# A change to a kernel

A Trainium2 kernel in Tile. Each change is traced through the code before it is run; then its result is given, and at the end why.

## The reference

~~~python
import jax, jax.numpy as jnp
from jax import lax
import numpy as np
D_MODEL = 1024
BATCH = 1
SEQ = 2048
DEPTH = 1
LRU_HEADS = 16
LRU_HEAD_DIM = 64
D_LRU = LRU_HEADS * LRU_HEAD_DIM
SC_GROUPS = 8
SC_GROUP_DIM = 64
D_SC = SC_GROUPS * SC_GROUP_DIM
D_MIX = D_LRU + D_SC
D_IN = 2 * D_LRU + 3 * D_SC
LRU_CONV_WIDTH = 4
SC_CONV_WIDTH = 3
RG_C = 8.0
D_FF = 3 * D_MODEL
FFN_CONV_WIDTH = 3
EPS = 1e-6
kernel_name = "hymba_style_rglru_shortconv_convffn"
def rms_norm(x, g):
    xf = x.astype(jnp.float32)
    y = xf * lax.rsqrt(jnp.mean(xf * xf, axis=-1, keepdims=True) + EPS)
    return (y * g.astype(jnp.float32)).astype(x.dtype)
def causal_dwconv(x, w):
    k_width = w.shape[0]
    s = x.shape[1]
    xp = jnp.pad(x, ((0, 0), (k_width - 1, 0), (0, 0)))
    y = xp[:, 0:s] * w[0]
    for k in range(1, k_width):
        y = y + xp[:, k:k + s] * w[k]
    return y
def rg_lru(x, wa, ba, wx, bx, lam):
    bsz, s, c = x.shape
    xh = x.reshape(bsz, s, LRU_HEADS, LRU_HEAD_DIM)
    r = jax.nn.sigmoid(jnp.einsum('bshi,hij->bshj', xh, wa).reshape(bsz, s, c) + ba)
    i = jax.nn.sigmoid(jnp.einsum('bshi,hij->bshj', xh, wx).reshape(bsz, s, c) + bx)
    log_a = -RG_C * r.astype(jnp.float32) * jax.nn.softplus(-lam.astype(jnp.float32))
    a = jnp.exp(log_a)
    mult = jnp.sqrt(-jnp.expm1(2.0 * log_a))
    b = mult * (i * x).astype(jnp.float32)
    def combine(left, right):
        a1, b1 = left
        a2, b2 = right
        return a1 * a2, a2 * b1 + b2
    _, h = lax.associative_scan(combine, (a, b), axis=1)
    return h.astype(x.dtype)
def setup_inputs(seed: int = 0) -> dict:
    key = jax.random.key(seed)
    ks = jax.random.split(key, 20)
    f32 = jnp.float32
    res_scale = (2.0 * DEPTH) ** -0.5
    x = jax.random.normal(ks[0], (BATCH, SEQ, D_MODEL), f32)
    norm1_g = 1.0 + 0.02 * jax.random.normal(ks[1], (DEPTH, D_MODEL), f32)
    w_in = jax.random.normal(ks[2], (DEPTH, D_MODEL, D_IN), f32) * D_MODEL ** -0.5
    lru_conv_w = jax.random.normal(ks[3], (DEPTH, LRU_CONV_WIDTH, D_LRU), f32) * LRU_CONV_WIDTH ** -0.5
    lru_conv_b = 0.02 * jax.random.normal(ks[4], (DEPTH, D_LRU), f32)
    lru_wa = jax.random.normal(ks[5], (DEPTH, LRU_HEADS, LRU_HEAD_DIM, LRU_HEAD_DIM), f32) * LRU_HEAD_DIM ** -0.5
    lru_ba = 0.02 * jax.random.normal(ks[6], (DEPTH, D_LRU), f32)
    lru_wx = jax.random.normal(ks[7], (DEPTH, LRU_HEADS, LRU_HEAD_DIM, LRU_HEAD_DIM), f32) * LRU_HEAD_DIM ** -0.5
    lru_bx = 0.02 * jax.random.normal(ks[8], (DEPTH, D_LRU), f32)
    u = jax.random.uniform(ks[9], (DEPTH, D_LRU), f32, minval=0.9, maxval=0.999)
    a0 = u ** (1.0 / RG_C)
    lru_lambda = jnp.log(a0) - jnp.log1p(-a0)
    sc_conv_w = jax.random.normal(ks[10], (DEPTH, SC_CONV_WIDTH, D_SC), f32) * SC_CONV_WIDTH ** -0.5
    w_out = jax.random.normal(ks[11], (DEPTH, D_MIX, D_MODEL), f32) * D_MIX ** -0.5 * res_scale
    norm2_g = 1.0 + 0.02 * jax.random.normal(ks[12], (DEPTH, D_MODEL), f32)
    w_up = jax.random.normal(ks[13], (DEPTH, D_MODEL, 2 * D_FF), f32) * D_MODEL ** -0.5
    ffn_conv_w = jax.random.normal(ks[14], (DEPTH, FFN_CONV_WIDTH, 2 * D_FF), f32) * FFN_CONV_WIDTH ** -0.5
    w_down = jax.random.normal(ks[15], (DEPTH, D_FF, D_MODEL), f32) * D_FF ** -0.5 * res_scale
    final_g = 1.0 + 0.02 * jax.random.normal(ks[16], (D_MODEL,), f32)
    return {"x": x, "norm1_g": norm1_g, "w_in": w_in, "lru_conv_w": lru_conv_w,
            "lru_conv_b": lru_conv_b, "lru_wa": lru_wa, "lru_ba": lru_ba, "lru_wx": lru_wx,
            "lru_bx": lru_bx, "lru_lambda": lru_lambda, "sc_conv_w": sc_conv_w, "w_out": w_out,
            "norm2_g": norm2_g, "w_up": w_up, "ffn_conv_w": ffn_conv_w, "w_down": w_down,
            "final_g": final_g}
def reference(x, norm1_g, w_in, lru_conv_w, lru_conv_b, lru_wa, lru_ba, lru_wx, lru_bx,
              lru_lambda, sc_conv_w, w_out, norm2_g, w_up, ffn_conv_w, w_down, final_g):
    splits = [D_LRU, 2 * D_LRU, 2 * D_LRU + D_SC, 2 * D_LRU + 2 * D_SC]
    for l in range(DEPTH):
        h = rms_norm(x, norm1_g[l])
        z = jnp.einsum('bsd,de->bse', h, w_in[l])
        lru_x, lru_gate, sc_b, sc_c, sc_x = jnp.split(z, splits, axis=-1)
        lru_x = causal_dwconv(lru_x, lru_conv_w[l]) + lru_conv_b[l]
        y_lru = rg_lru(lru_x, lru_wa[l], lru_ba[l], lru_wx[l], lru_bx[l], lru_lambda[l]) \
            * jax.nn.gelu(lru_gate)
        y_sc = sc_b * causal_dwconv(sc_c * sc_x, sc_conv_w[l])
        y_mix = jnp.concatenate([y_lru, y_sc], axis=-1)
        x = x + jnp.einsum('bse,ed->bsd', y_mix, w_out[l])
        h = rms_norm(x, norm2_g[l])
        u = causal_dwconv(jnp.einsum('bsd,df->bsf', h, w_up[l]), ffn_conv_w[l])
        gate, up = jnp.split(u, 2, axis=-1)
        x = x + jnp.einsum('bsf,fd->bsd', jax.nn.gelu(gate) * up, w_down[l])
    return rms_norm(x, final_g)
_drawn_inputs = setup_inputs
def setup_inputs(seed=0):
    import zlib
    import numpy as np
    out = dict(_drawn_inputs(seed))
    spreads = {}
    factors = {'norm1_g': 3.493,
     'lru_ba': 55.859,
     'lru_bx': 57.883,
     'norm2_g': 17.363,
     'final_g': 8.176,
     'lru_conv_b': 5.713}
    for name, (base, spread) in spreads.items():
        noise = np.random.default_rng([zlib.crc32(name.encode()), seed]).standard_normal(out[name].shape)
        drawn = base * np.exp(spread * noise) if base else spread * noise
        out[name] = __import__('jax').numpy.asarray(drawn.astype(out[name].dtype))
    for name, factor in factors.items():
        out[name] = (out[name] * factor).astype(out[name].dtype)
    return out
~~~

## The kernel

This version passes the check below.

~~~python
from contextlib import ExitStack
import concourse.bass as bass
import concourse.tile as tile
from concourse import mybir
from concourse._compat import with_exitstack
F32 = mybir.dt.float32
F32R = mybir.dt.float32r
AF = mybir.ActivationFunctionType
ALU = mybir.AluOpType
P = 128
D = 1024
S = 2048
KC = D // P
T = 1024
NB = 512
NH = S // T
NLRU = 8
NSC = 4
NFF = 24
UNITS = [(u[0], int(u[1])) for u in "L0 L1 S0 L2 L3 S1 L4 L5 S2 L6 L7 S3".split()]
EPS = 1e-6
HP = 120
HW = 90
WARM = 11
NOUT = NLRU + NSC
NI = NFF // 2
W_OPS = ["W21", "W11", "W22", "W12"]
S_OPS = ["S1", "S2", "S3", "S4"]
F_OPS = ["B11", "B21", "B22", "T1", "T2", "T3", "T4"]
SWEEPS = [
    ("W11", "B11", True),
    ("S1", "T1", False),
    ("S2", "T2", True),
    ("W12", "B21", False),
    ("S3", "T3", True),
    ("S4", "B22", False),
    ("W22", "T4", True),
]
TAKEN = [
    [("11", 1, False)],
    [("12", 1, False), ("22", -1, False)],
    [("12", 1, False)],
    [("11", 1, True)],
    [("22", -1, True)],
    [("12", 1, True)],
    [("21", -1, True)],
]
PLACE = {"11": (0, 0), "12": (0, 1), "21": (1, 0), "22": (1, 1)}
O_G1, O_G2, O_GF = 0, 8, 16
O_LCW = 24
O_LCB = O_LCW + 32
O_BA = O_LCB + 8
O_BX = O_BA + 8
O_LAM = O_BX + 8
O_SCW = O_LAM + 8
O_FCW = O_SCW + 12
NPAR = O_FCW + 144
@with_exitstack
def block_kernel(
    ctx: ExitStack,
    tc: tile.TileContext,
    xT: bass.AP,
    w_in: bass.AP,
    w_gate: bass.AP,
    w_out: bass.AP,
    w_up: bass.AP,
    w_down: bass.AP,
    par: bass.AP,
    yT: bass.AP,
):
    nc = tc.nc
    ctx.enter_context(tc.manual_schedule(engines={mybir.EngineType.PE, mybir.EngineType.SP}))
    cp = ctx.enter_context(tc.tile_pool(name="cp", bufs=1))
    sb = ctx.enter_context(tc.tile_pool(name="sb", bufs=1))
    ub = ctx.enter_context(tc.tile_pool(name="ub", bufs=1))
    dr = ctx.enter_context(tc.tile_pool(name="dr", bufs=1, space=bass.MemoryType.DRAM))
    pp = ctx.enter_context(tc.tile_pool(name="pp", bufs=8, space=bass.MemoryType.PSUM))
    prm = cp.tile([P, NPAR], F32, name="prm")
    nc.sync.dma_start(prm, par)
    ones = cp.tile([P, P], F32, name="ones")
    nc.gpsimd.memset(ones, 1.0 / D)
    ones_r = cp.tile([P, P], F32R, name="ones_r")
    nc.scalar.activation(ones_r, ones, AF.Copy)
    eps = cp.tile([P, 1], F32, name="eps")
    nc.gpsimd.memset(eps, EPS)
    c8 = cp.tile([P, NLRU], F32, name="c8")
    nc8 = cp.tile([P, NLRU], F32, name="nc8")
    xl_halo = cp.tile([P, NLRU, 3], F32, name="xl_halo")
    h_last = cp.tile([P, NLRU], F32, name="h_last")
    p_halo = cp.tile([P, NSC, 2], F32, name="p_halo")
    u_halo = cp.tile([P, 2 * NFF, 2], F32, name="u_halo")
    y_d = [[dr.tile([P, T], F32, name=f"y_d{h}_{k}") for k in range(NOUT)] for h in range(NH)]
    f_d = [{o: [dr.tile([P, 2, NB], F32, name=f"f_d{h}_{o}_{k}") for k in range(NI // 2)] for o in F_OPS} for h in range(NH)]
    s_d = {o: [dr.tile([P, 2, NB], F32, name=f"s_d{o}_{k}") for k in range(NI // 2)] for o in S_OPS}
    x2_d = [[dr.tile([2, P, T], F32, name=f"x2_d{h}_{m}") for m in range(KC // 2)] for h in range(NH)]
    x3_d = [dr.tile([2, P, T], F32, name=f"x3_d{m}") for m in range(KC // 2)]
    def col(o):
        return prm[:, o : o + 1]
    def page(name, tag, bufs):
        return sb.tile([P, 2, NB], F32, name=name, tag=tag, bufs=bufs)
    def act(name):
        return page(name, "act", 28)
    def wpage(name):
        return page(name, "w", 10)
    def tmp(name):
        return page(name, "tmp", 7)
    def big(name):
        return ub.tile([P, T + 3], F32, name=name, tag="u", bufs=4)
    def raw_tile(name):
        return sb.tile([P, 6, NB], F32, name=name, tag="wr", bufs=2)
    def pst(name):
        return pp.tile([P, NB], F32, name=name, tag="ps")
    def pst2(name):
        return [pst(f"{name}_b{b}") for b in range(T // NB)]
    def flat(t):
        return t.rearrange("p a b -> p (a b)")
    def r32(ap):
        return ap.bitcast(F32R)
    def blk(b):
        return slice(b * NB, (b + 1) * NB)
    def decay_rates():
        z = cp.tile([P, NLRU], F32, name="dz")
        t = cp.tile([P, NLRU], F32, name="dt")
        e = cp.tile([P, NLRU], F32, name="de")
        s2 = cp.tile([P, NLRU], F32, name="ds2")
        lam = prm[:, O_LAM : O_LAM + NLRU]
        nc.vector.tensor_scalar(z, lam, -1.0, None, ALU.mult)
        nc.vector.tensor_tensor(z, z, lam, ALU.max)
        nc.scalar.activation(t, z, AF.Tanh, scale=1.0 / 16.0)
        nc.vector.tensor_scalar(e, t, 1.0, None, ALU.add)
        nc.vector.reciprocal(e, e)
        nc.vector.tensor_scalar(t, t, -1.0, 1.0, ALU.mult, ALU.add)
        nc.vector.tensor_tensor(e, e, t, ALU.mult)
        for _ in range(3):
            nc.vector.tensor_tensor(e, e, e, ALU.mult)
        nc.vector.tensor_scalar(t, e, 2.0, None, ALU.add)
        nc.vector.reciprocal(t, t)
        nc.vector.tensor_tensor(t, t, e, ALU.mult)
        nc.vector.tensor_tensor(s2, t, t, ALU.mult)
        nc.vector.tensor_scalar(e, s2, 1.0 / 21.0, None, ALU.mult)
        for k in range(9, 0, -1):
            nc.vector.scalar_tensor_tensor(e, e, 1.0 / (2 * k + 1), s2, ALU.add, ALU.mult)
        nc.vector.scalar_tensor_tensor(e, e, 1.0, t, ALU.add, ALU.mult)
        nc.vector.tensor_scalar(t, lam, -1.0, 0.0, ALU.mult, ALU.max)
        nc.vector.scalar_tensor_tensor(t, e, 2.0, t, ALU.mult, ALU.add)
        nc.vector.tensor_scalar(c8, t, 8.0, None, ALU.mult)
        nc.vector.tensor_scalar(nc8, t, -8.0, None, ALU.mult)
    waiting = []
    def defer(n, dst, src):
        waiting.append([n, dst, src])
    def tick():
        for w in waiting:
            w[0] -= 1
        while waiting and waiting[0][0] <= 0:
            _, dst, src = waiting.pop(0)
            nc.sync.dma_start(dst, src)
    def split(hi, lo, src):
        nc.scalar.activation(r32(hi), src, AF.Copy)
        nc.vector.tensor_tensor(r32(lo), src, hi, ALU.subtract)
    def mm3(ps, w, x, first, last):
        (whi, wlo), (xhi, xlo) = w, x
        for i, (a, b) in enumerate(((whi, xhi), (whi, xlo), (wlo, xhi))):
            nc.tensor.matmul(ps, r32(a), r32(b), start=(first and i == 0), stop=(last and i == 2))
    gate_raw = {}
    def load_parts(src, name, parts, gate=None):
        tile_ = raw_tile(f"wr_{name}")
        raw = flat(tile_)
        hi = flat(wpage(f"wh_{name}"))
        lo = flat(wpage(f"wl_{name}"))
        n = T // parts
        for i in range(parts):
            ks = slice(i * n, (i + 1) * n)
            nc.sync.dma_start(raw[:, ks], src[:, ks])
            with tc.high_priority(offset=HW):
                split(hi[:, ks], lo[:, ks], raw[:, ks])
            if gate is not None and i == 0:
                gate_raw[gate] = tile_[:, 4, : 2 * P]
                nc.sync.dma_start(gate_raw[gate], w_gate[gate])
            yield hi, lo
    def load_weights(src, name, gate=None):
        out = next(load_parts(src, name, 1, gate))
        tick()
        return out
    def wcol(hl, k):
        s = slice(k * P, (k + 1) * P)
        return hl[0][:, s], hl[1][:, s]
    def product_step(ps, w, x, first, last):
        (whi, wlo), (xhi, xlo) = w, x
        for i, (a, b) in enumerate(((whi, xhi), (whi, xlo), (wlo, xhi))):
            for t in range(T // NB):
                nc.tensor.matmul(
                    ps[t], r32(a), r32(b[:, blk(t)]), start=(first and i == 0), stop=(last and i == 2)
                )
    def product(ps, wts, acts):
        n = len(acts)
        for k in range(n):
            product_step(ps, wcol(wts, k), acts[k], k == 0, k == n - 1)
    def add_square(acc, src, first, name, eng):
        if first:
            nc.scalar.activation(acc, src, AF.Square)
        else:
            sq = flat(tmp(f"sq_{name}"))[:, : src.shape[-1]]
            nc.scalar.activation(sq, src, AF.Square)
            eng.tensor_tensor(acc, acc, sq, ALU.add)
    def mean_split(acc, name):
        n = acc.shape[-1]
        hi = flat(tmp(f"rh_{name}"))[:, :n]
        lo = flat(tmp(f"rl_{name}"))[:, :n]
        with tc.high_priority(offset=HP):
            split(hi, lo, acc)
        return hi, lo
    def inv_rms(acc, name, parts=None):
        n = acc.shape[-1]
        terms = parts or mean_split(acc, name)
        pss = [pst(f"ms_{name}_{t}") for t in range(0, n, NB)]
        for i, x in enumerate(terms):
            for b, p in enumerate(pss):
                nc.tensor.matmul(p, ones_r, r32(x[:, blk(b)]), start=i == 0, stop=i == len(terms) - 1)
        with tc.high_priority(offset=HP):
            y = flat(tmp(f"ry_{name}"))[:, :n]
            for b, p in enumerate(pss):
                nc.scalar.activation(y[:, blk(b)], p, AF.Abs_reciprocal_sqrt, bias=eps)
                nc.vector.scalar_tensor_tensor(acc[:, blk(b)], p, EPS, y[:, blk(b)], ALU.add, ALU.mult)
            nc.vector.scalar_tensor_tensor(acc, acc, -0.5, y, ALU.mult, ALU.mult)
            nc.vector.scalar_tensor_tensor(acc, acc, 1.5, y, ALU.add, ALU.mult)
        return acc
    def with_halo(name, n, half, store):
        t = big(name)
        if half == 0:
            nc.gpsimd.memset(t[:, 0:n], 0.0)
        else:
            nc.gpsimd.tensor_copy(t[:, 0:n], store)
        return t
    def keep_halo(t, n, half, store):
        if half < NH - 1:
            nc.gpsimd.tensor_copy(store, t[:, T : T + n])
    def conv(dst, src, taps, o_w, bias=None):
        last = taps - 1
        if bias is None:
            nc.scalar.activation(dst, src[:, last : last + T], AF.Copy, scale=col(o_w + last))
        else:
            nc.scalar.activation(dst, src[:, last : last + T], AF.Identity, scale=col(o_w + last), bias=bias)
        for k in range(last - 1, -1, -1):
            nc.vector.scalar_tensor_tensor(dst, src[:, k : k + T], col(o_w + k), dst, ALU.mult, ALU.add)
    def lru_conv(c, half, ps, rs):
        xl = with_halo(f"xl{half}_{c}", 3, half, xl_halo[:, c, :])
        evac(xl[:, 3 : 3 + T], ps, rs)
        keep_halo(xl, 3, half, xl_halo[:, c, :])
        cv = flat(act(f"cv{half}_{c}"))
        conv(cv, xl, 4, O_LCW + 4 * c, bias=col(O_LCB + c))
        xc = (flat(act(f"xch{half}_{c}")), flat(act(f"xcl{half}_{c}")))
        split(xc[0], xc[1], cv)
        return xc, cv
    def lru_gate(c, half, ps, rs):
        g = flat(act(f"g{half}_{c}"))
        evac(g, ps, rs)
        return g
    def gate_weights(c, half):
        raw = gate_raw[c]
        gw = flat(act(f"gw{half}_{c}"))
        hi, lo = gw[:, 0 : 2 * P], gw[:, 2 * P : 4 * P]
        with tc.high_priority(offset=HW):
            split(hi, lo, raw)
        return hi, lo
    def lru_gates(c, half, xc, gw):
        pss = []
        for g, name in enumerate("ri"):
            ps = pst2(f"z{name}{half}_{c}")
            product_step(ps, wcol(gw, g), xc, True, True)
            pss.append(ps)
        return pss
    def lru_scan(c, half, cv, g, ps_r, ps_i):
        n = f"{half}_{c}"
        r, i, a = (flat(act(f"{x}{n}")) for x in "ria")
        with tc.high_priority(offset=HP):
            for dst, ps, o in ((r, ps_r, O_BA), (i, ps_i, O_BX)):
                for b, p in enumerate(ps):
                    nc.scalar.activation(dst[:, blk(b)], p, AF.Sigmoid, bias=col(o + c))
        nc.vector.tensor_tensor(i, i, cv, ALU.mult)
        m = cv
        nc.scalar.activation(a, r, AF.Exp, scale=nc8[:, c : c + 1])
        nc.scalar.activation(m, r, AF.Tanh, scale=c8[:, c : c + 1])
        nc.scalar.activation(r, a, AF.Square)
        nc.vector.scalar_tensor_tensor(m, r, 1.0, m, ALU.add, ALU.mult)
        nc.scalar.activation(m, m, AF.Sqrt)
        nc.vector.tensor_tensor(i, i, m, ALU.mult)
        h = r
        init = 0.0 if half == 0 else h_last[:, c : c + 1]
        nc.vector.tensor_tensor_scan(h, a, i, init, ALU.mult, ALU.add)
        if half < NH - 1:
            nc.gpsimd.tensor_copy(h_last[:, c : c + 1], h[:, T - 1 : T])
        nc.scalar.activation(g, g, AF.Gelu_apprx_tanh)
        nc.vector.tensor_tensor(h, g, h, ALU.mult)
        return h
    def in_product(o, half, acts):
        ps = pst2(f"zin{half}_{o}")
        product(ps, load_weights(w_in[o], f"in{half}_{o}", o - NLRU if NLRU <= o < 2 * NLRU else None), acts)
        return ps
    def evac(dst, ps, rs):
        with tc.high_priority(offset=HP):
            for b, p in enumerate(ps):
                nc.vector.tensor_tensor(dst[:, blk(b)], p, rs[:, blk(b)], ALU.mult)
    def sc_first(s, half, acts, rs, ps):
        cc = flat(act(f"cc{half}_{s}"))
        evac(cc, ps, rs)
        ps = in_product(24 + s, half, acts)
        pr = with_halo(f"pr{half}_{s}", 2, half, p_halo[:, s, :])
        evac(pr[:, 2 : 2 + T], ps, rs)
        nc.vector.tensor_tensor(pr[:, 2 : 2 + T], pr[:, 2 : 2 + T], cc, ALU.mult)
        keep_halo(pr, 2, half, p_halo[:, s, :])
        return pr
    def sc_second(s, half, acts, rs, pr):
        ps = in_product(16 + s, half, acts)
        sbt = flat(act(f"sb{half}_{s}"))
        evac(sbt, ps, rs)
        cv = flat(act(f"sv{half}_{s}"))
        conv(cv, pr, 3, O_SCW + 3 * s)
        nc.vector.tensor_tensor(cv, cv, sbt, ALU.mult)
        return cv
    def x_prep(half, k, parts=1):
        x = (flat(act(f"x{half}_{k}")) if half == 0 else big(f"x{half}_{k}"))[:, :T]
        hi = flat(act(f"xh{half}_{k}"))
        lo = flat(act(f"xl{half}_{k}"))
        g = col(O_G1 + k)
        n = T // parts
        for i in range(parts):
            ts = slice(i * n, (i + 1) * n)
            nc.sync.dma_start(x[:, ts], xT[k, :, half * T + i * n : half * T + (i + 1) * n])
            nc.scalar.activation(r32(hi[:, ts]), x[:, ts], AF.Copy, scale=g)
            nc.vector.scalar_tensor_tensor(r32(lo[:, ts]), x[:, ts], g, hi[:, ts], ALU.mult, ALU.subtract)
        return hi, lo, x
    def x_square(half, k, acc, x):
        add_square(acc, x, k == 0, f"a{half}_{k}", nc.vector)
    def first_product(unit):
        kind, c = unit
        return c if kind == "L" else 20 + c
    def in_phase(half, acts, acc, between):
        if half == 0:
            acts = []
            loads = [load_parts(w_in[o], f"in{half}_{o}", KC // 2, g) for o, g in ((0, None), (NLRU, 0))]
            wts = [None, None]
            pss = [pst2(f"zin{half}_{o}") for o in (0, NLRU)]
            xs = []
            for k in range(KC):
                for i, ld in enumerate(loads):
                    wts[i] = next(ld, wts[i])
                hi, lo, x = x_prep(half, k, 2 if k == 0 else 1)
                acts.append((hi, lo))
                xs.append(x)
                for ps, wt in zip(pss, wts):
                    product_step(ps, wcol(wt, k), acts[k], k == 0, k == KC - 1)
            for k in range(KC):
                x_square(half, k, acc, xs[k])
        else:
            pss = [in_product(o, half, acts) for o in (0, NLRU)]
        parts = mean_split(acc, f"a{half}")
        gw = gate_weights(0, half)
        ps_2 = in_product(1, half, acts) if half == 0 else None
        rs = inv_rms(acc, f"a{half}", parts)
        xc, cv = lru_conv(0, half, pss[0], rs)
        if half == 0:
            decay_rates()
        cur = (xc, cv, lru_gate(0, half, pss[1], rs))
        ps_n = None
        for n, (kind, c) in enumerate(UNITS):
            nxt = UNITS[n + 1] if n + 1 < len(UNITS) else None
            if kind == "L":
                if len(cur) < 3:
                    cur = (*cur, lru_gate(c, half, in_product(NLRU + c, half, acts), rs))
                xc, cv, g = cur
                ps_n = ps_2 or in_product(first_product(nxt), half, acts)
                ps_2 = None
                ps_g = in_product(NLRU + nxt[1], half, acts) if n == 0 else None
                if n > 0:
                    gw = gate_weights(c, half)
                gates = lru_gates(c, half, xc, gw)
                if nxt[0] == "L":
                    cur = lru_conv(nxt[1], half, ps_n, rs)
                    if ps_g is not None:
                        cur = (*cur, lru_gate(nxt[1], half, ps_g, rs))
                y = lru_scan(c, half, cv, g, *gates)
            else:
                pr = sc_first(c, half, acts, rs, ps_n)
                y = sc_second(c, half, acts, rs, pr)
                if nxt is not None:
                    ps_n = in_product(first_product(nxt), half, acts)
                    cur = lru_conv(nxt[1], half, ps_n, rs)
            defer(4, y_d[half][n], y)
            between(n)
    def load_k2(src, spilled, t, k, name, ypage):
        raw = raw_tile(f"wr_{name}_{k}")
        w = raw[:, 0:4, :].rearrange("p (k a) c -> p k (a c)", k=2)
        nc.sync.dma_start(w, src[k : k + 2].rearrange("k p m -> p k m"))
        for i in range(2):
            nc.sync.dma_start(raw[:, 4 + i, :], spilled[k + i][:, blk(t)])
        tick()
        out = []
        for i in range(2):
            hi = flat(wpage(f"wh_{name}_{k + i}"))
            lo = flat(wpage(f"wl_{name}_{k + i}"))
            yb = ypage(f"yb_{name}_{k + i}")
            with tc.high_priority(offset=HW):
                split(yb[:, 0, :], yb[:, 1, :], raw[:, 4 + i, :])
                split(hi, lo, w[:, i, :])
            out.append(((hi, lo), yb))
        return out
    def project(half, nk, src, spilled, name, residual, done, beside, late=None, last_k=0):
        step = 0
        for t in range(T // NB):
            pss = [pst(f"{name}{half}_{t}_{i}") for i in range(KC)]
            fin = last_k if t == T // NB - 1 else 0
            held = []
            res = None
            def steps(k, wt, yb, ms):
                for m in ms:
                    mm3(pss[m], wcol(wt, m), (yb[:, 0, :], yb[:, 1, :]), k == 0, k == nk - 1)
            wts = None
            for k in range(nk):
                if k % 2 == 0:
                    wts = load_k2(src, spilled, t, k, f"{name}{half}_{t}", act if last_k else wpage)
                wt, yb = wts[k % 2]
                if k == nk - 4:
                    res = [residual(t, i) for i in range(KC // 2)]
                if t > 0 and late is not None and k < 3:
                    if k == 2:
                        late()
                    steps(k, wt, yb, range(KC - 1))
                    held.append((k, wt, yb))
                    if k == 2:
                        for h in held:
                            steps(*h, (KC - 1,))
                        held = []
                elif k >= nk - fin:
                    held.append((k, wt, yb))
                else:
                    steps(k, wt, yb, range(KC))
                beside(step)
                step += 1
            for i in range(KC // 2):
                for m in (2 * i, 2 * i + 1) if held else ():
                    for h in held:
                        steps(*h, (m,))
                    with tc.high_priority(offset=HP):
                        nc.vector.tensor_tensor(res[i][:, m % 2, :], pss[m], res[i][:, m % 2, :], ALU.add)
                    done(t, i, res[i], m % 2)
                if not held:
                    with tc.high_priority(offset=HP):
                        for m in range(2):
                            nc.vector.tensor_tensor(res[i][:, m, :], pss[2 * i + m], res[i][:, m, :], ALU.add)
                    done(t, i, res[i], None)
    def add_squares(acc, t, i, r, name):
        a = acc[:, blk(t)]
        sq = tmp(f"sq_{name}_{t}_{i}")
        nc.scalar.activation(flat(sq), flat(r), AF.Square)
        if i == 0:
            nc.vector.tensor_tensor(a, sq[:, 0, :], sq[:, 1, :], ALU.add)
        else:
            nc.vector.tensor_tensor(a, a, sq[:, 0, :], ALU.add)
            nc.vector.tensor_tensor(a, a, sq[:, 1, :], ALU.add)
    def res_page(name):
        return ub.tile([P, 2, NB], F32, name=name, tag="u", bufs=4)
    def x_residual(half):
        def get(t, i):
            r = res_page(f"xr{half}_{t}_{i}")
            o = half * T + t * NB
            nc.sync.dma_start(r, xT[2 * i : 2 * i + 2, :, o : o + NB].rearrange("m p c -> p m c"))
            return r
        return get
    def x2_residual(half, alloc):
        def get(t, i):
            r = alloc(f"x2r{half}_{t}_{i}")
            nc.sync.dma_start(r, x2_d[half][i][:, :, blk(t)].rearrange("m p c -> p m c"))
            return r
        return get
    def store_pair(dst, t, r):
        defer(1, dst[:, :, blk(t)].rearrange("m p c -> p m c"), r)
    def h_prep(half, k, rs):
        a = big(f"ha{half}_{k}")[:, :T]
        b = big(f"hb{half}_{k}")[:, :T]
        for t, kk in ((a, k), (b, k + 4)):
            nc.sync.dma_start(t, x2_d[half][kk // 2][kk % 2])
            nc.vector.scalar_tensor_tensor(t, t, col(O_G2 + kk), rs, ALU.mult, ALU.mult)
        c = flat(tmp(f"hc{half}_{k}"))
        q = flat(tmp(f"hq{half}_{k}"))[:, :NB]
        t0, t1 = blk(0), blk(1)
        nc.vector.tensor_tensor(c[:, t0], a[:, t0], a[:, t1], ALU.subtract)
        nc.vector.scalar_tensor_tensor(c[:, t1], c[:, t0], -1.0, b[:, t1], ALU.mult, ALU.subtract)
        nc.vector.tensor_tensor(a[:, t1], b[:, t1], a[:, t1], ALU.subtract)
        nc.vector.scalar_tensor_tensor(q, c[:, t1], -1.0, b[:, t0], ALU.mult, ALU.subtract)
        out = {}
        for t, names in ((a, ("B11", "T3")), (b, ("B21", "B22")), (c, ("T1", "T2"))):
            hi, lo = act(f"hh{names[0]}{half}_{k}"), act(f"hl{names[0]}{half}_{k}")
            split(flat(hi), flat(lo), t)
            for i, n in enumerate(names):
                out[n] = (hi[:, i, :], lo[:, i, :])
        t4 = act(f"ht{half}_{k}")
        split(t4[:, 0, :], t4[:, 1, :], q)
        out["T4"] = (t4[:, 0, :], t4[:, 1, :])
        return out
    def up_weights(half, j):
        n = f"up{half}_{j}"
        raw = raw_tile(f"wr_{n}")
        for dst, ch in ((raw[:, 1:4:2, :], j), (raw[:, 0:3:2, :], NFF + j)):
            nc.sync.dma_start(dst, w_up[ch].rearrange("p (h c) -> p h c", h=2))
        tick()
        def two(lo_i, hi_i, name):
            src = raw[:, lo_i : hi_i + 1 : hi_i - lo_i, :]
            hi, lo = wpage(f"wh{name}_{n}"), wpage(f"wl{name}_{n}")
            split(hi, lo, src)
            return [(hi[:, i, :], lo[:, i, :]) for i in range(2)]
        def add(o, a, b):
            nc.vector.tensor_tensor(raw[:, o, :], raw[:, a, :], raw[:, b, :], ALU.add)
        add(4, 2, 0)
        w11, s1 = two(1, 4, "a")
        add(5, 4, 1)
        w12, s2 = two(3, 5, "b")
        add(1, 1, 0)
        s3, w22 = two(1, 2, "c")
        add(0, 5, 3)
        d = wpage(f"whd_{n}")
        split(d[:, 0, :], d[:, 1, :], raw[:, 0, :])
        return {"W11": w11, "W12": w12, "W22": w22, "S1": s1, "S2": s2, "S3": s3, "S4": (d[:, 0, :], d[:, 1, :])}
    class Pair:
        def __init__(self, half, j, hs, wt):
            self.half, self.j, self.hs, self.wt = half, j, hs, wt
            self.x, self.a, self.c = None, None, None
        def run(self, ps, w, x, first, last):
            hi, lo = self.wt[w]
            for k in range(4):
                s = slice(k * P, (k + 1) * P)
                f, l = first and k == 0, last and k == 3
                for i, (p, o) in enumerate(((hi, 0), (hi, 1), (lo, 0))):
                    nc.tensor.matmul(
                        ps,
                        r32(p[:, s]),
                        r32(self.hs[k][x][o]),
                        start=f and i == 0,
                        stop=l and i == 2,
                        skip_group_check=True,
                    )
        def copy(self, dst):
            with tc.high_priority(offset=HP):
                nc.scalar.activation(dst, self.x, AF.Copy)
        def add(self, dst, ps):
            with tc.high_priority(offset=HP):
                nc.vector.tensor_tensor(dst, ps, dst, ALU.add)
        def begin(self):
            n = f"{self.half}_{self.j}"
            self.ug = with_halo(f"ug{n}", 2, self.half, u_halo[:, self.j, :])
            self.un = with_halo(f"un{n}", 2, self.half, u_halo[:, NFF + self.j, :])
            self.g = [self.ug[:, 2 + b * NB : 2 + (b + 1) * NB] for b in range(2)]
            self.n = [self.un[:, 2 + b * NB : 2 + (b + 1) * NB] for b in range(2)]
            self.x = pst(f"zx{n}")
            self.run(self.x, "W11", "B11", True, False)
            self.copy(self.g[0])
        def sum1(self):
            self.c = pst(f"zc{self.half}_{self.j}")
            self.run(self.c, "S1", "T1", True, False)
        def second(self):
            a = pst(f"za{self.half}_{self.j}")
            self.run(a, "W12", "B21", True, True)
            self.add(self.g[0], a)
        def middle(self, between):
            self.run(self.x, "S2", "T2", False, False)
            self.copy(self.g[1])
            between()
            self.run(self.x, "S3", "T3", False, False)
            self.copy(self.n[1])
            self.add(self.n[1], self.c)
        def fourth(self):
            self.run(self.x, "W22", "T4", False, True)
            self.copy(self.n[0])
            keep_halo(self.un, 2, self.half, u_halo[:, NFF + self.j, :])
        def end(self):
            self.run(self.c, "S4", "B22", False, True)
            self.add(self.g[1], self.c)
            keep_halo(self.ug, 2, self.half, u_halo[:, self.j, :])
    even = []
    def up_rest(half, j, ug, un):
        cg, cu = flat(tmp(f"cg{half}_{j}")), flat(tmp(f"cu{half}_{j}"))
        conv(cu, un, 3, O_FCW + 3 * (NFF + j))
        conv(cg, ug, 3, O_FCW + 3 * j)
        nc.scalar.activation(cg, cg, AF.Gelu_apprx_tanh)
        nc.vector.scalar_tensor_tensor(cu, cg, -1.0, cu, ALU.mult, ALU.mult)
        when = 1 if j < NFF - 2 else 3
        i = j // 2
        def put(op, src):
            defer(when, f_d[half][op][i // 2][:, i % 2, :], src)
        t0, t1 = blk(0), blk(1)
        if j % 2 == 0:
            put("B11", cu[:, t0])
            even.append(cu)
            return
        a, b, c, d = even.pop(), cu, cg, flat(tmp(f"tt{half}_{j}"))
        put("B21", b[:, t0])
        put("B22", b[:, t1])
        nc.vector.tensor_tensor(c[:, t0], a[:, t0], a[:, t1], ALU.subtract)
        nc.vector.tensor_tensor(d[:, t0], b[:, t1], a[:, t1], ALU.subtract)
        nc.vector.scalar_tensor_tensor(c[:, t1], c[:, t0], -1.0, b[:, t1], ALU.mult, ALU.subtract)
        nc.vector.scalar_tensor_tensor(d[:, t1], c[:, t1], -1.0, b[:, t0], ALU.mult, ALU.subtract)
        put("T1", c[:, t0])
        put("T2", c[:, t1])
        put("T3", d[:, t0])
        put("T4", d[:, t1])
    def up_phase(half, hs, between):
        wts = [up_weights(half, 0), up_weights(half, 1)]
        cur = Pair(half, 0, hs, wts[0])
        cur.begin()
        cur.sum1()
        for j in range(NFF):
            if j + 2 < NFF:
                wts.append(up_weights(half, j + 2))
            nxt = Pair(half, j + 1, hs, wts[j + 1]) if j + 1 < NFF else None
            if nxt is None:
                cur.middle(cur.sum1)
                cur.second()
                cur.fourth()
            else:
                cur.middle(cur.second)
                nxt.begin()
                cur.fourth()
                if j + 2 < NFF:
                    nxt.sum1()
            cur.end()
            up_rest(half, j, cur.ug, cur.un)
            cur = nxt
            between(j)
    def down_sums(i):
        a, b, c = tmp(f"sa{i}"), tmp(f"sb{i}"), tmp(f"sc{i}")
        for o, dst in zip(W_OPS, (a[:, 0, :], a[:, 1, :], b[:, 0, :], b[:, 1, :])):
            nc.sync.dma_start(dst, w_down[W_OPS.index(o), i // 2].rearrange("p (k c) -> p k c", k=2)[:, i % 2, :])
        add = nc.vector.tensor_tensor
        add(c[:, 0, :], a[:, 0, :], b[:, 0, :], ALU.add)
        add(c[:, 1, :], c[:, 0, :], a[:, 1, :], ALU.add)
        add(a[:, 0, :], a[:, 0, :], a[:, 1, :], ALU.add)
        add(b[:, 1, :], c[:, 1, :], b[:, 1, :], ALU.add)
        for o, src in zip(S_OPS, (c[:, 0, :], c[:, 1, :], a[:, 0, :], b[:, 1, :])):
            defer(3, s_d[o][i // 2][:, i % 2, :], src)
    def sweeps(half, wsrc, fsrc, ni, name, residual, done, beside, tail=0):
        keep = None
        res = {}
        step = 0
        for s, (wo, fo, on_x) in enumerate(SWEEPS):
            if s == 0:
                xs = [pst(f"{name}x{half}_{m}") for m in range(4)]
            ps = xs if on_x else [pst(f"{name}y{half}_{s}_{m}") for m in range(4)]
            first, last = s == 0 or not on_x, s == len(SWEEPS) - 1
            held = []
            def mm(ms, wt, ft, i, k):
                for m in ms:
                    c = slice(m * P, (m + 1) * P)
                    w = (wt[0][:, k, c], wt[1][:, k, c])
                    for n, (p, x) in enumerate(((w[0], ft[0]), (w[0], ft[1]), (w[1], ft[0]))):
                        nc.tensor.matmul(
                            ps[m],
                            r32(p),
                            r32(x[:, k, :]),
                            start=first and i == 0 and n == 0,
                            stop=(last or not on_x) and i == ni - 1 and n == 2,
                            skip_group_check=True,
                        )
            for i2 in range(ni // 2):
                raw = raw_tile(f"wr_{name}{half}_{s}_{i2}")
                nc.sync.dma_start(raw[:, 0:2, :], wsrc(wo, i2))
                nc.sync.dma_start(raw[:, 2:4, :], fsrc[fo][i2])
                tick()
                parts = []
                with tc.high_priority(offset=HW):
                    for o, n in ((0, "w"), (2, "f")):
                        hi, lo = wpage(f"{n}h_{name}{half}_{s}_{i2}"), wpage(f"{n}l_{name}{half}_{s}_{i2}")
                        split(hi, lo, raw[:, o : o + 2, :])
                        parts.append((hi, lo))
                if i2 == 1:
                    for key, _, _ in TAKEN[s]:
                        if key not in res:
                            res[key] = [residual(key, p) for p in range(2)]
                for k in range(2):
                    if last and 2 * i2 + k >= ni - tail:
                        held.append((*parts, 2 * i2 + k, k))
                    else:
                        mm(range(4), *parts, 2 * i2 + k, k)
                beside(step)
                step += 1
            for m in range(4):
                for h in held:
                    mm((m,), *h)
                for key, sign, final in TAKEN[s]:
                    r = res[key][m // 2][:, m % 2, :]
                    with tc.high_priority(offset=HP):
                        nc.vector.tensor_tensor(r, r, ps[m], ALU.add if sign > 0 else ALU.subtract)
                    if final:
                        done(key, m, res[key][m // 2])
    def nothing(_):
        pass
    warm = pst("warm")
    for i in range(WARM):
        nc.tensor.matmul(warm[:, :P], ones, ones, start=True, stop=True)
    def acc_tile(name):
        return flat(tmp(f"ss_{name}"))
    ss1 = [None, None]
    ss2 = [None, None]
    ss1[0] = acc_tile("a0")
    in_phase(0, None, ss1[0], down_sums)
    x1 = []
    ss1[1] = acc_tile("a1")
    ss2[0] = acc_tile("b0")
    def x1_beside(s):
        if s in (4, 5, 6, 7, 16, 17, 18, 19):
            hi, lo, x = x_prep(1, len(x1))
            x_square(1, len(x1), ss1[1], x)
            x1.append((hi, lo))
    def out_done(half):
        def done(t, i, r, part):
            store_pair(x2_d[half][i], t, r)
            add_squares(ss2[half], t, i, r, f"b{half}")
        return done
    project(0, NOUT, w_out, y_d[0], "o", x_residual(0), out_done(0), x1_beside)
    rs2 = [[], []]
    def late_mean(acc, name, out, first):
        held = []
        def between(n):
            if n == first:
                held.append(mean_split(acc, name))
            elif n == first + 1:
                out.append(inv_rms(acc, name, held[0]))
        return between
    in_phase(1, x1, ss1[1], late_mean(ss2[0], "b0", rs2[0], 1))
    hs = [[], []]
    ss2[1] = acc_tile("b1")
    def h_beside(half, at):
        def beside(s):
            if s in at:
                hs[half].append(h_prep(half, len(hs[half]), rs2[half][0]))
        return beside
    project(1, NOUT, w_out, y_d[1], "o", x_residual(1), out_done(1), h_beside(0, (3, 6, 16, 18)))
    up_phase(0, hs[0], late_mean(ss2[1], "b1", rs2[1], 1))
    ss3 = acc_tile("c0")
    def down_w(o, i2):
        if o in W_OPS:
            return w_down[W_OPS.index(o), i2].rearrange("p (k c) -> p k c", k=2)
        return s_d[o][i2]
    def down_residual(half, alloc):
        def get(key, p):
            mh, t = PLACE[key]
            r = alloc(key, f"x2r{half}_{key}_{p}")
            nc.sync.dma_start(r, x2_d[half][2 * mh + p][:, :, blk(t)].rearrange("m p c -> p m c"))
            return r
        return get
    def down0_done(key, m, r):
        if m % 2 == 0:
            return
        mh, t = PLACE[key]
        store_pair(x3_d[2 * mh + m // 2], t, r)
        add_squares(ss3, t, 0 if key in ("11", "22") and m == 1 else 1, r, f"c0{key}{m}")
    sweeps(
        0,
        down_w,
        f_d[0],
        NI,
        "d",
        down_residual(0, lambda key, n: res_page(n) if key == "21" else act(n)),
        down0_done,
        h_beside(1, (4, 12, 25, 37)),
    )
    rs3 = []
    up_phase(1, hs[1], late_mean(ss3, "c0", rs3, 1))
    def scaled(ap, m, rs):
        nc.vector.scalar_tensor_tensor(ap, ap, col(O_GF + m), rs, ALU.mult, ALU.mult)
    accl = [flat(tmp(f"ss_l{t}"))[:, :NB] for t in range(2)]
    kept = {}
    terms = []
    def down1_beside(s):
        if s >= 4 and s % 4 == 0 and s // 4 <= KC // 2:
            i = s // 4 - 1
            for m in range(2):
                t = act(f"fx{i}_{m}")
                nc.sync.dma_start(flat(t), x3_d[i][m])
                scaled(flat(t), 2 * i + m, rs3[0])
                defer(1, yT[2 * i + m, :, 0:T], flat(t))
        if s == 6 * (NI // 2) + 1:
            finish_block(1, inv_rms(accl[1], "l1"))
    def finish_block(t, rs):
        for key in ("12", "22") if t else ("11", "21"):
            mh = PLACE[key][0]
            for p, r in enumerate(kept[key]):
                for m in range(2):
                    scaled(r[:, m, :], 4 * mh + 2 * p + m, rs)
                c = 4 * mh + 2 * p
                o = T + t * NB
                defer(1, yT[c : c + 2, :, o : o + NB].rearrange("m p c -> p m c"), r)
    def down1_done(key, m, r):
        t = PLACE[key][1]
        if m % 2 == 0:
            kept.setdefault(key, []).append(r)
        with tc.high_priority(offset=HP if key == "21" else 0):
            if key == "21" and m == 3:
                sq = flat(tmp("sq_last"))[:, :NB]
                nc.scalar.activation(sq, r[:, 1, :], AF.Square)
                terms.extend(mean_split(sq, "l2"))
                return
            add_square(accl[t], r[:, m % 2, :], key in ("11", "22") and m == 0, f"l{key}_{m}", nc.vector)
            if key == "21" and m == 2:
                terms.extend(mean_split(accl[0], "l0"))
    sweeps(1, down_w, f_d[1], NI, "d", down_residual(1, lambda key, n: act(n)), down1_done, down1_beside, tail=4)
    finish_block(0, inv_rms(accl[0], "l0", terms))
    tick()
def _cols(a):
    import numpy as np
    a = np.asarray(a)
    return a.reshape(-1, P).T
def _taps(a):
    import numpy as np
    a = np.asarray(a)
    k, c = a.shape
    return a.reshape(k, c // P, P).transpose(2, 1, 0).reshape(P, -1)
def _arrange(i):
    import numpy as np
    f = {k: np.asarray(v) for k, v in i.items()}
    x = f["x"]
    out = {}
    out["xT"] = x[0].T.reshape(KC, P, S)
    out["w_in"] = f["w_in"][0].reshape(KC, P, 28, P).transpose(2, 1, 0, 3).reshape(28, P, D)
    wg = np.zeros((NLRU, P, 2, P), x.dtype)
    for g, name in enumerate(("lru_wa", "lru_wx")):
        w = f[name][0].reshape(NLRU, 2, 64, 64)
        wg[:, 0:64, g, 0:64] = w[:, 0]
        wg[:, 64:128, g, 64:128] = w[:, 1]
    out["w_gate"] = wg.reshape(NLRU, P, 2 * P)
    w = f["w_out"][0].reshape(NOUT, P, D)
    out["w_out"] = w[[c if kind == "L" else NLRU + c for kind, c in UNITS]]
    w = f["w_down"][0].reshape(NI // 2, 2, 2, P, 2, NB)
    out["w_down"] = np.stack(
        [w[:, :, kh, :, mh].transpose(0, 2, 1, 3).reshape(NI // 2, P, T) for mh, kh in ((1, 0), (0, 0), (1, 1), (0, 1))]
    )
    out["w_up"] = f["w_up"][0].reshape(KC, P, 2 * NFF, P).transpose(2, 1, 0, 3).reshape(2 * NFF, P, D)
    out["par"] = np.concatenate(
        [
            _cols(f["norm1_g"][0]),
            _cols(f["norm2_g"][0]),
            _cols(f["final_g"]),
            _taps(f["lru_conv_w"][0]),
            _cols(f["lru_conv_b"][0]),
            _cols(f["lru_ba"][0]),
            _cols(f["lru_bx"][0]),
            _cols(f["lru_lambda"][0]),
            _taps(f["sc_conv_w"][0]),
            _taps(f["ffn_conv_w"][0]),
        ],
        axis=1,
    )
    return {k: np.ascontiguousarray(v) for k, v in out.items()}
_INS = ["xT", "w_in", "w_gate", "w_out", "w_up", "w_down", "par"]
def kernel(**inputs):
    import numpy as np
    import concourse.bacc as bacc
    from concourse.bass_utils import run_bass_kernel_spmd
    nc = bacc.Bacc("TRN2", target_bir_lowering=False, num_devices=1, dynamic_dma_scratch_size=1024)
    arranged = _arrange(inputs)
    arrays, args = {}, []
    for name in _INS:
        a = arranged[name]
        arrays[f"in_{name}"] = a
        args.append(nc.dram_tensor(f"in_{name}", a.shape, mybir.dt.from_np(a.dtype), kind="ExternalInput").ap())
    args.append(nc.dram_tensor("out_yT", (KC, P, S), F32, kind="ExternalOutput").ap())
    with tile.TileContext(nc) as tc:
        block_kernel(tc, *args)
    r = run_bass_kernel_spmd(nc, [arrays], core_ids=[0])
    y = r.results[0]["out_yT"]
    return np.ascontiguousarray(y.reshape(D, S).T).reshape(1, S, D)
~~~

## The check

Each version is built for the chip and then run in the instruction-level simulator with its race detector on. The run must end, and the outputs must be finite and agree with the reference within bounds. A version can fail by a data race, a semaphore race, a deadlock, NaN or inf, wrong values, a read of memory that it has not written, or a refusal by the build. The simulator fills memory that was never written with NaN and refuses most reads of bytes that still belong to an earlier tile. Tile gives a tile its slot at its first write; tiles of one tag take their slots in the order in which the code first writes them, while other ready work may be reordered; a deadlock over slots is found when the kernel is built.

## Change 1, to the kernel above

~~~diff
--- before.py
+++ after.py
@@ -104,8 +104,8 @@
         return page(name, "w", 10)
     def tmp(name):
         return page(name, "tmp", 7)
-    def big(name):
-        return ub.tile([P, T + 3], F32, name=name, tag="u", bufs=4)
+    def big(name, side):
+        return ub.tile([P, T + 3], F32, name=name, tag="ab"[side], bufs=2)
     def raw_tile(name):
         return sb.tile([P, 6, NB], F32, name=name, tag="wr", bufs=2)
     def pst(name):
@@ -224,8 +224,8 @@
             nc.vector.scalar_tensor_tensor(acc, acc, -0.5, y, ALU.mult, ALU.mult)
             nc.vector.scalar_tensor_tensor(acc, acc, 1.5, y, ALU.add, ALU.mult)
         return acc
-    def with_halo(name, n, half, store):
-        t = big(name)
+    def with_halo(name, n, half, store, side):
+        t = big(name, side)
         if half == 0:
             nc.gpsimd.memset(t[:, 0:n], 0.0)
         else:
@@ -243,7 +243,7 @@
         for k in range(last - 1, -1, -1):
             nc.vector.scalar_tensor_tensor(dst, src[:, k : k + T], col(o_w + k), dst, ALU.mult, ALU.add)
     def lru_conv(c, half, ps, rs):
-        xl = with_halo(f"xl{half}_{c}", 3, half, xl_halo[:, c, :])
+        xl = with_halo(f"xl{half}_{c}", 3, half, xl_halo[:, c, :], c % 2)
         evac(xl[:, 3 : 3 + T], ps, rs)
         keep_halo(xl, 3, half, xl_halo[:, c, :])
         cv = flat(act(f"cv{half}_{c}"))
@@ -304,7 +304,7 @@
         cc = flat(act(f"cc{half}_{s}"))
         evac(cc, ps, rs)
         ps = in_product(24 + s, half, acts)
-        pr = with_halo(f"pr{half}_{s}", 2, half, p_halo[:, s, :])
+        pr = with_halo(f"pr{half}_{s}", 2, half, p_halo[:, s, :], 0)
         evac(pr[:, 2 : 2 + T], ps, rs)
         nc.vector.tensor_tensor(pr[:, 2 : 2 + T], pr[:, 2 : 2 + T], cc, ALU.mult)
         keep_halo(pr, 2, half, p_halo[:, s, :])
@@ -318,7 +318,7 @@
         nc.vector.tensor_tensor(cv, cv, sbt, ALU.mult)
         return cv
     def x_prep(half, k, parts=1):
-        x = (flat(act(f"x{half}_{k}")) if half == 0 else big(f"x{half}_{k}"))[:, :T]
+        x = (flat(act(f"x{half}_{k}")) if half == 0 else big(f"x{half}_{k}", k % 2))[:, :T]
         hi = flat(act(f"xh{half}_{k}"))
         lo = flat(act(f"xl{half}_{k}"))
         g = col(O_G1 + k)
@@ -457,11 +457,11 @@
         else:
             nc.vector.tensor_tensor(a, a, sq[:, 0, :], ALU.add)
             nc.vector.tensor_tensor(a, a, sq[:, 1, :], ALU.add)
-    def res_page(name):
-        return ub.tile([P, 2, NB], F32, name=name, tag="u", bufs=4)
+    def res_page(name, side):
+        return ub.tile([P, 2, NB], F32, name=name, tag="ab"[side], bufs=2)
     def x_residual(half):
         def get(t, i):
-            r = res_page(f"xr{half}_{t}_{i}")
+            r = res_page(f"xr{half}_{t}_{i}", i % 2)
             o = half * T + t * NB
             nc.sync.dma_start(r, xT[2 * i : 2 * i + 2, :, o : o + NB].rearrange("m p c -> p m c"))
             return r
@@ -472,11 +472,11 @@
             nc.sync.dma_start(r, x2_d[half][i][:, :, blk(t)].rearrange("m p c -> p m c"))
             return r
         return get
-    def store_pair(dst, t, r):
-        defer(1, dst[:, :, blk(t)].rearrange("m p c -> p m c"), r)
+    def store_pair(dst, t, r, when=1):
+        defer(when, dst[:, :, blk(t)].rearrange("m p c -> p m c"), r)
     def h_prep(half, k, rs):
-        a = big(f"ha{half}_{k}")[:, :T]
-        b = big(f"hb{half}_{k}")[:, :T]
+        a = big(f"ha{half}_{k}", 0)[:, :T]
+        b = big(f"hb{half}_{k}", 0)[:, :T]
         for t, kk in ((a, k), (b, k + 4)):
             nc.sync.dma_start(t, x2_d[half][kk // 2][kk % 2])
             nc.vector.scalar_tensor_tensor(t, t, col(O_G2 + kk), rs, ALU.mult, ALU.mult)
@@ -546,8 +546,8 @@
                 nc.vector.tensor_tensor(dst, ps, dst, ALU.add)
         def begin(self):
             n = f"{self.half}_{self.j}"
-            self.ug = with_halo(f"ug{n}", 2, self.half, u_halo[:, self.j, :])
-            self.un = with_halo(f"un{n}", 2, self.half, u_halo[:, NFF + self.j, :])
+            self.ug = with_halo(f"ug{n}", 2, self.half, u_halo[:, self.j, :], 0)
+            self.un = with_halo(f"un{n}", 2, self.half, u_halo[:, NFF + self.j, :], 1)
             self.g = [self.ug[:, 2 + b * NB : 2 + (b + 1) * NB] for b in range(2)]
             self.n = [self.un[:, 2 + b * NB : 2 + (b + 1) * NB] for b in range(2)]
             self.x = pst(f"zx{n}")
@@ -582,7 +582,7 @@
         conv(cg, ug, 3, O_FCW + 3 * j)
         nc.scalar.activation(cg, cg, AF.Gelu_apprx_tanh)
         nc.vector.scalar_tensor_tensor(cu, cg, -1.0, cu, ALU.mult, ALU.mult)
-        when = 1 if j < NFF - 2 else 3
+        when = 1 if j < NFF - 2 else 6
         i = j // 2
         def put(op, src):
             defer(when, f_d[half][op][i // 2][:, i % 2, :], src)
@@ -636,6 +636,13 @@
         add(b[:, 1, :], c[:, 1, :], b[:, 1, :], ALU.add)
         for o, src in zip(S_OPS, (c[:, 0, :], c[:, 1, :], a[:, 0, :], b[:, 1, :])):
             defer(3, s_d[o][i // 2][:, i % 2, :], src)
+    def sums_at(first, i0, also=None):
+        def between(n):
+            if also is not None:
+                also(n)
+            if first <= n < first + NI // 2:
+                down_sums(i0 + n - first)
+        return between
     def sweeps(half, wsrc, fsrc, ni, name, residual, done, beside, tail=0):
         keep = None
         res = {}
@@ -700,7 +707,7 @@
     ss1 = [None, None]
     ss2 = [None, None]
     ss1[0] = acc_tile("a0")
-    in_phase(0, None, ss1[0], down_sums)
+    in_phase(0, None, ss1[0], sums_at(3, 0))
     x1 = []
     ss1[1] = acc_tile("a1")
     ss2[0] = acc_tile("b0")
@@ -724,7 +731,7 @@
             elif n == first + 1:
                 out.append(inv_rms(acc, name, held[0]))
         return between
-    in_phase(1, x1, ss1[1], late_mean(ss2[0], "b0", rs2[0], 1))
+    in_phase(1, x1, ss1[1], sums_at(3, NI // 2, late_mean(ss2[0], "b0", rs2[0], 1)))
     hs = [[], []]
     ss2[1] = acc_tile("b1")
     def h_beside(half, at):
@@ -750,7 +757,7 @@
         if m % 2 == 0:
             return
         mh, t = PLACE[key]
-        store_pair(x3_d[2 * mh + m // 2], t, r)
+        store_pair(x3_d[2 * mh + m // 2], t, r, 2 if key == "21" else 4)
         add_squares(ss3, t, 0 if key in ("11", "22") and m == 1 else 1, r, f"c0{key}{m}")
     sweeps(
         0,
@@ -758,9 +765,9 @@
         f_d[0],
         NI,
         "d",
-        down_residual(0, lambda key, n: res_page(n) if key == "21" else act(n)),
+        down_residual(0, lambda key, n: res_page(n, "21 12".split().index(key)) if key in ("21", "12") else act(n)),
         down0_done,
-        h_beside(1, (4, 12, 25, 37)),
+        h_beside(1, (4, 12, 25, 34)),
     )
     rs3 = []
     up_phase(1, hs[1], late_mean(ss3, "c0", rs3, 1))
@@ -787,7 +794,7 @@
                     scaled(r[:, m, :], 4 * mh + 2 * p + m, rs)
                 c = 4 * mh + 2 * p
                 o = T + t * NB
-                defer(1, yT[c : c + 2, :, o : o + NB].rearrange("m p c -> p m c"), r)
+                defer(4, yT[c : c + 2, :, o : o + NB].rearrange("m p c -> p m c"), r)
     def down1_done(key, m, r):
         t = PLACE[key][1]
         if m % 2 == 0:
~~~

### Trace

1. The hunks, in order.
 - `big`: the tag "u" with 4 buffers becomes tags "a" and "b" with 2 each. The total space is unchanged.
 - `with_halo`, `lru_conv`, `sc_first`, `x_prep`, `res_page` and `x_residual` pass a side: `c % 2`, 0, `k % 2`, `i % 2`.
 - `store_pair` gains `when`. `h_prep` puts both inputs on side 0.
 - `begin` puts `ug` on "a" and `un` on "b".
 - `up_rest`: the delay for j >= 22 goes from 3 to 6 ticks (`f_d` stores, "tmp" slots).
 - `sums_at`: `down_sums` moves to n = 3..8 of both input phases.
 - `down0_done`: delay 2 for "21", 4 otherwise. Residual "12" moves from "act" to tag "b". The last `h_prep` moves from step 37 to 34.
 - `finish_block`: delay goes from 1 to 4.

2. Tags "a" and "b" in the input phases: can the two-slot rings block?
 - Units run L0(a), L1(b), S0(a), L2(a), L3(b), S1(a). Each tile is released by its own `conv` and halo copy.
 - S0's `pr` is consumed inside `sc_second`, before L2's `xl` is written.
 - In `project(0)`, residuals at steps 8 and 20 take a, b, a, b. `x_prep` at 4..7 and 16..19 alternates. The stores use delay 1, so the first four leave at the tick of step 12 and free the slots before step 16.
 - No stall remains.

3. `project(1)` with `h_prep` at 3, 6, 16, 18: both tiles take "a".
 - The residuals of step 8 come after the second `h_prep`, whose pages end in `split` and the combinations.
 - The first residuals are stored at step 12, before 16. The second four are requested at step 20, after 18.
 - This closes.

4. `down_sums` in the second input phase: "tmp" has 7 slots, of which `rs` and `rs2[0]` hold two.
 - A set holds a, b, c until its stores. The queue pops only its head (`waiting[0][0] <= 0`), and y's delay of 4 stands ahead of each set.
 - L units give 2 ticks here, S units 3. At n=4, set n=3 still holds 3, so 5 slots are used; the DMAs fill a and b, making 7. c waits, but DVE writes c, so SP is not stopped.
 - By n=5 five ticks have passed since n=3, so that set's stores have issued and its three slots can return. Sets 5 to 8 repeat this: at most one older unissued set when the next begins (ticks 2, 2, 3 for n=6, 7, 8).
 - i runs 0..5 and then 6..11, so `s_d` is complete before the sweeps. No cycle.

5. `sweeps(0)` slots: six steps per sweep.
 - "12" is requested at step 7 on "b", after `un` 22 and 23 are consumed. It is final after step 35, and its stores issue at step 39, before the next `un`.
 - `h_prep` at 4, 12, 25, 34 uses "a". "21" is requested at step 37, after the last of these.
 - "act": each `h_prep` makes 3*2+1 = 7 pages, so four make 28, all of it. "11" is final after 23 and stored at 27. "22" is final after 29 and stored at the tick of 33, ahead of step 34. It fits.
 - "21" with delay 2 leaves at the second `up_weights` of the next phase, before `begin` needs "a". Closed.

6. "tmp" in the same place: after j=23 the live tiles are `rs2[1]`, `cu22`, `cu23`, `cg23`, `tt23`, which is 5. `h_prep` at step 4 adds `hc` and `hq`: 7. It just fits; the held stores cause no cycle.

7. The same delay seen from the reader: does j=22's `put("B11", cu[:, t0])` reach `f_d` before it is read?
 - The destination is i = 11, so `f_d[0]["B11"][5][:, 1, :]`, with `when` 6.
 - Ticks after it: `up_weights` runs only under `if j + 2 < NFF`, so j=22 and j=23 give none. `late_mean` and `h_prep` tick nothing. The next ticks are one per step in `sweeps`.
 - Step 0: 6 to 5. Step 1: 4. Step 2: 3. Step 3: 2. Step 4: 1. Step 5: 0, so the store is issued by step 5's `tick()`.
 - Sweep 0 is `("W11", "B11", True)`, and at i2=5, step 5, the code runs `nc.sync.dma_start(raw[:, 2:4, :], fsrc[fo][i2])` and only then `tick()`.
 - The load of `f_d[0]["B11"][5]` therefore precedes the store of its second half in program order. Tile can order the later store only after this read, not before it.

8. Does anything else write those bytes first? Each `f_d` tile is a separate DRAM tile. Only half 0's j=20 writes `[:, 0, :]`, and only j=22 writes `[:, 1, :]`. So 512 columns on 128 partitions are unwritten at the read. With the earlier delay 3, the store left at step 2.
 - Other operands: T1[5] is read at step 11 and T2[5] at 17, after the tick of step 5. Only B11 is hit.

9. `sweeps(1)` repeats the fault on `f_d[1]["B11"][5]`, later.

10. `finish_block` delay 4: the call at step 37 is followed by ticks 38, 39, 40, 41, so those stores issue. The last call, `finish_block(0, ...)`, is followed by a single `tick()`: 4 becomes 3 and the `while` pops nothing. The `yT` columns T..T+NB of all eight chunks are never written. This is a second certain fault, met after the first.

11. Operand legality: no new engine operand appears; only tags, delays and call sites change. The deferred calls remain plain SP DMAs.

12. Ranking: the slot rings close, so the build should finish. In the run, step 5 of `sweeps(0)` loads half a DRAM tile before its only store, on every schedule, since SP keeps code order and the store is coded after the load. That read of never-written memory should come first; it may be reported as NaN. The missing final stores would fail the output even without it. Forecast: an uninitialised read.

Verdict before the run: it reads memory that it has not written, or goes out of bounds (chance of passing: 2 in 100).

### Result

The version produced NaN or inf.

~~~text
NonfiniteError: f_d0_B11_5_114 has 65536 nan elements, 50%
~~~

## Trying a fix

Steps 7 and 8 found this fault: `f_d0_B11_5` with 65536 NaN, 50%, is the unwritten 128 by 512 half. Delay 6 must become at most 5. Step 10's `finish_block(0, ...)` also needs delay 1 for its single tick.

~~~diff
--- before.py
+++ after.py
@@ -583,5 +583,5 @@
         nc.scalar.activation(cg, cg, AF.Gelu_apprx_tanh)
         nc.vector.scalar_tensor_tensor(cu, cg, -1.0, cu, ALU.mult, ALU.mult)
-        when = 1 if j < NFF - 2 else 6
+        when = 1 if j < NFF - 2 else 5
         i = j // 2
         def put(op, src):
@@ -795,5 +795,5 @@
                 c = 4 * mh + 2 * p
                 o = T + t * NB
-                defer(4, yT[c : c + 2, :, o : o + NB].rearrange("m p c -> p m c"), r)
+                defer(4 if t else 1, yT[c : c + 2, :, o : o + NB].rearrange("m p c -> p m c"), r)
     def down1_done(key, m, r):
         t = PLACE[key][1]
~~~

Delay 5 issues the j=22 stores at step 4's tick, one step before the `B11` load, in both halves. Their "tmp" slots come back before the `h_prep` of step 4. Block 1's output leaves at tick 41, so block 0's entries reach the head and leave at the final tick. The remaining risk is a wrong count elsewhere, such as the 28 "act" pages at step 34, but the build already accepted a tighter version. Chance of passing: 90 in 100.

The patched version passed the check.

The run confirms that both halves build and end with right outputs; it was not run on a chip. Both faults are cured without added waits. It gives up one tick for j = 22 and 23 and three for block 0. "Delay 6 must become at most 5" holds for j = 22 only: j = 23 is first read in step 11. "A tighter version" is untrue of step 34's "act" pages: the same 28. Neither hunk was run alone.

## Why change 1 failed

The deciding rule comes from the code: SP is in `manual_schedule`, and a deferred store exists only from the tick that pops it. Tile orders that later store after the read, never before. Delay 3 had kept it ahead, popping the store in step 2. A chip would be harmed too: the same order loads whatever that DRAM held. For the output, a deferral needs at least as many later ticks as its delay; 1 had matched the single last `tick()`.

The trace in hindsight. Steps 7 and 8 decided it. Step 12 also foresaw that the read could surface as NaN.

One count in step 6 is off. Just after j = 23, `cu21`, `cg21` and `tt21` are live too: their stores were deferred by 1 after the last `up_weights` tick and leave only at the tick of step 0, so with them the list is 8 for 7 slots and `tt23` waits for that tick. By step 4 they are stored, so the 7 there and the conclusion stand.

A deadlock over slots is found at the build, and the failing version reached its run, so the slot rings of steps 2 to 6 close. The pass of the patched version agrees for the same tags, though there the stores of j = 22 and 23 are issued at the tick of step 4, before `h_prep`, so the full count of step 6 does not arise in it.

The faults of steps 9 and 10 are real by the code, but no run showed either alone: the failing run stopped at the first one, and the patched version has neither.

To carry over. When the delay of a tick-counted store is raised, count the ticks from the `defer` to the first load of the same bytes, including whether the load stands before the `tick()` in its step. An entry leaves only after every entry ahead of it, so a raised delay can also hold back the stores queued behind it. Also count the ticks left after the last `defer` of the kernel.
